# A change to a kernel

A Trainium2 kernel in raw Bass. Each change is traced through the code before it is run; then its result is given, and at the end why.

## The inputs

From the reference program:

~~~python
D_MODEL = 1024
BATCH = 1
SEQ = 256
DEPTH = 1
NORM_EPS = 1e-6
N_BRANCHES = 4
BRANCH_WIDTH = 512
D_FF = 4 * D_MODEL
Q_BLOCK = 128
DN_HEADS = 4
DN_HEAD_DIM = 128
DN_CONV = 4
DN_CHUNK = 64
MLA_HEADS = 4
MLA_Q_RANK = 256
MLA_KV_RANK = 128
MLA_NOPE = 128
MLA_ROPE = 64
MLA_V = 128
MLA_QK_DIM = MLA_NOPE + MLA_ROPE
ROPE_THETA = 10000.0
SG_GROUPS = 4
SG_GROUP_DIM = 128
SG_CHUNK = 128
FOX_HEADS = 4
FOX_HEAD_DIM = 128
IN_SPLITS = (
    3 * DN_HEADS * DN_HEAD_DIM,
    DN_HEADS * DN_HEAD_DIM,
    DN_HEADS,
    DN_HEADS,
    MLA_Q_RANK,
    MLA_KV_RANK,
    MLA_ROPE,
    SG_GROUPS * SG_GROUP_DIM,
    SG_GROUPS * SG_GROUP_DIM,
    3 * FOX_HEADS * FOX_HEAD_DIM,
    FOX_HEADS,
    N_BRANCHES * D_MODEL,
)
D_IN = sum(IN_SPLITS)
DEPTH_2 = 2
PLE_DIM = 256
N_EVEN = (DEPTH_2 + 1) // 2
N_ODD = DEPTH_2 // 2
SSD_HEADS = 16
SSD_HEAD_DIM = 64
SSD_INNER = SSD_HEADS * SSD_HEAD_DIM
SSD_GROUPS = 2
SSD_HPG = SSD_HEADS // SSD_GROUPS
SSD_STATE = 128
def setup_inputs(seed=0):
    out = dict(first_inputs(seed))
    for name, value in second_inputs(seed + 1).items():
        if name != "x":
            out[name + "_2"] = value
    return out
def setup_inputs(seed=0):
    import zlib
    import numpy as np
    out = dict(_drawn_inputs(seed))
    spreads = {}
    factors = {'mla_q_norm_g': 5.233,
     'mla_kv_norm_g': 3.37,
     'mla_qk_q_g': 5.053,
     'mla_qk_k_g': 5.242,
     'fox_q_norm_g': 4.035,
     'fox_k_norm_g': 4.323,
     'ssd_conv_b_2': 8.0,
     'ssd_d_2': 47.886,
     'ssd_norm_w_2': 200.0,
     'b_qkv_2': 8.0,
     'attn_sinks_2': 8.0,
     'b_o_2': 5.099,
     'b_ple_gate_2': 8.0,
     'dn_a_log': 32.6,
     'sg_v_norm_g': 3.476,
     'dn_dt_bias': 8.0,
     'dn_out_norm_g': 3.189}
    for name, (base, spread) in spreads.items():
        noise = np.random.default_rng([zlib.crc32(name.encode()), seed]).standard_normal(out[name].shape)
        drawn = base * np.exp(spread * noise) if base else spread * noise
        out[name] = jnp.asarray(drawn.astype(out[name].dtype))
    for name, factor in factors.items():
        out[name] = (out[name] * factor).astype(out[name].dtype)
    return out
~~~

## The kernel

This version passes the check below. Parts that the changes do not touch are left out, as marked.

~~~python
from contextlib import ExitStack
import numpy as np
import concourse.bass as bass
from concourse import mybir
F32 = mybir.dt.float32
F32R = mybir.dt.float32r
I32 = mybir.dt.int32
ACT = mybir.ActivationFunctionType
ALU = mybir.AluOpType
AX_X = mybir.AxisListType.X
P = 128
TOK = 256
NT = TOK // P
D = 1024
# ... lines 15 to 19 left out
W = 512
# ... lines 21 to 27 left out
SSD_H, SSD_D, SSD_N, SSD_G = 16, 64, 128, 2
# ... lines 29 to 41 left out
AHEAD = SPLIT - 1
# ... lines 43 to 90 left out
    for part, k0 in (("a", KD), ("b", 0)):
# ... lines 92 to 125 left out
    plan, at = {}, 0
# ... lines 127 to 156 left out
    at, cols = 0, []
# ... lines 158 to 170 left out
    out, at = {}, 0
# ... lines 172 to 175 left out
def build(nc, a, out):
# ... lines 177 to 183 left out
    with ctx:
# ... lines 185 to 192 left out
        XThi = sb("XThi", [P, KD, TOK], F32R)
        XTlo = sb("XTlo", [P, KD, TOK], F32R)
# ... lines 195 to 210 left out
        def con(name):
            at, n = C[name]
            return ct[:, at:at + n]
        ident = con("ident")
        ones = con("ones")
# ... lines 216 to 294 left out
        dtv = sb("dtv", [P, NT, SSD_H])
        da = sb("da", [P, NT, SSD_H])
        ea2 = sb("ea2", [P, SSD_H])
        acs = sb("acs", [P, 3, SSD_H])
        eac = sb("eac", [P, 2, SSD_H])
# ... lines 300 to 303 left out
        xdt = sb("xdt", [P, NT, D], where=m3a)
# ... lines 305 to 313 left out
        zz = sb("zz", [P, NT, D], where=m3)
        yd = sb("yd", [P, NT, D], where=m3)
        bmt = sb("bmt", [P, 2 * P], where=m3)
        cbm = sb("cbm", [P, 4, P], where=m3)
        em = sb("em", [P, 4, 4, P], where=m3)
        xe = sb("xe", [P, D], where=m3)
        hst = sb("hst", [P, D], where=m3)
        m3b = ExitStack()
        xbcT = sb("xbcT", [P, 12, TOK], where=m3b)
# ... lines 323 to 358 left out
        pm = ctx.enter_context(nc.psum_tensor("pm", [P, 4, BANK], F32))
# ... lines 360 to 367 left out
        S = {n: sem(n) for n in names}
# ... lines 369 to 378 left out
        def begun(name, n):
            return chunks[name][1] + n
# ... lines 381 to 440 left out
        def _(act):
            seq = [0]
            def link(ins):
                seq[0] += 1
                ins.then_inc(S["act_seq"], 1)
                act.wait_ge(S["act_seq"], seq[0])
            def fn(out_, in_, func, **k):
                return nc.scalar.activation(out_, in_, func, **k)
# ... lines 449 to 451 left out
            def high_halves(until):
                while split[0] < min(until, len(units)):
                    u = split[0]
                    w, k, nk, c0, width = units[u]
                    act.wait_ge(s_raw[u % RAW], 16 * arrived[u])
                    if u >= SPLIT:
                        act.wait_ge(S["w_used"], u - SPLIT + 1)
                    fn(whi[:, u % SPLIT, 0:nk, 0:width], raw[:, u % RAW, 0:nk, 0:width],
                       ACT.Copy).then_inc(S["w_hi"], 1)
                    split[0] += 1
# ... lines 462 to 468 left out
            def turn(name, hi, gain=None, first=0, stop=None):
                g0, n, nf = turns[name]
                for g in range(first, n if stop is None else stop):
# ... lines 472 to 474 left out
                    if gain is None:
                        fn(hi[:, 2 * g:2 * g + k, :], bank, ACT.Copy).then_inc(S["t_hi"], 1)
# ... lines 477 to 480 left out
            def turn_tile(name, hi, t):
                g0 = turns[name][0]
                for h in range(2):
# ... lines 484 to 486 left out
                    fn(hi[:, 4 * h:4 * h + 4, t * P:(t + 1) * P], bank, ACT.Copy).then_inc(S["t_hi"], 1)
# ... lines 488 to 504 left out
            fn(colA[:], pm[:, 0, 0:n_a], ACT.Copy)
            fn(colB[:], pm[:, 0, P:P + n_b], ACT.Copy).then_inc(S["cols"], 1)
# ... lines 507 to 527 left out
            fn(abc[:], accT("abc")[:, :, 0:ABC], ACT.Copy).then_inc(evac_at("abc")[0], 1)
# ... lines 529 to 536 left out
            sums = pm[:].rearrange("p a b -> p (a b)")
            link(fn(sums, sums, ACT.Ln, bias=eps6))
            logs()
            fn(sums, sums, ACT.Exp, scale=-0.5).then_inc(S["dn_rn"], 1)
            leave("z", zs[:], ACT.Silu)
            high_halves(begun("fq", 2) + AHEAD)
# ... lines 543 to 547 left out
            for j in range(2):
                fn(by_tile(d_br[diag(j)]), own(2, j), ACT.Copy)
# ... lines 550 to 553 left out
            high_halves(begun("fk", 3) + AHEAD)
            leave("fk", fx[:, :, W:2 * W])
            for s in range(6):
                for hf in range(2):
                    act.wait_ge(S["dn_t1"], 2 * s + hf + 1)
                    cols = slice(hf * TOK, (hf + 1) * TOK)
                    fn((d_t1 if s else d_x)[:, cols], pm[:, 2 * hf, 0:TOK], ACT.Copy).then_inc(S["dn_t1c"], 1)
# ... lines 561 to 565 left out
            fn(d_u, pm[:, 0:2, :].rearrange("p a b -> p (a b)"), ACT.Copy)
            fn(d_w.rearrange("p (k j s) -> p j k s", j=2, s=64), pm[:, 2:4, :].rearrange("p j (k s) -> p j k s", s=64), ACT.Copy).then_inc(S["dn_uws"], 1)
# ... lines 568 to 590 left out
            for t in range(NT):
                fn(abc[:, t, 8:8 + MLA_QR], abc[:, t, 8:8 + MLA_QR], ACT.Copy, scale=rs1[:, 24 + 2 * t:25 + 2 * t])
                last = fn(abc[:, t, 8 + MLA_QR:8 + 3 * P], abc[:, t, 8 + MLA_QR:8 + 3 * P], ACT.Copy,
                          scale=rs1[:, 25 + 2 * t:26 + 2 * t])
            last.then_inc(S["m_cn"], 1)
            high_halves(begun("gate0_0", 2) + AHEAD)
# ... lines 597 to 606 left out
            high_halves(begun("gate0_1", 3) + AHEAD)
# ... lines 608 to 615 left out
            fn(BRhi[:, branch_tiles(2), :].rearrange("p a b -> p (a b)"),
               pm[:, 0:2, :].rearrange("p a b -> p (a b)"), ACT.Copy).then_inc(S["s_hi"], 1)
# ... lines 618 to 624 left out
            for j in range(2):
                ready(f"ukv{j}")
                view = accT(f"ukv{j}").rearrange("p t (h d) -> p t h d", h=2)
                fn(mq[:, 1, :, 2 * j:2 * j + 2, 0:NOPE], view[:, :, :, 0:NOPE], ACT.Copy)
                fn(mv[:].rearrange("p t (h d) -> p t h d", h=4)[:, :, 2 * j:2 * j + 2, :],
                   view[:, :, :, NOPE:NOPE + P], ACT.Copy).then_inc(evac_at(f"ukv{j}")[0], 1)
# ... lines 631 to 633 left out
            for i in range(2):
                act.wait_ge(S["m_ss"], i + 1)
                rstd(rs[:, 8 * i:8 * i + 8], ss[:, 8 * i:8 * i + 8], QK, eps6).then_inc(S["m_rn"], 1)
                if i == 0:
                    squared(1)
                    high_halves(begun("gate2_0", 3) + AHEAD)
            gate(2, 0)
            high_halves(begun("br2_0", 0) + AHEAD)
            act.wait_ge(S["m_tn"], 1)
            fn(mT[:].rearrange("p a b -> p (a b)"), pm[:].rearrange("p a b -> p (a b)"), ACT.Copy)\
# ... lines 644 to 646 left out
            fn(mR[:].rearrange("p a b -> p (a b)"), pm[0:ROPE].rearrange("p a b -> p (a b)"), ACT.Copy)\
                .then_inc(S["m_trc"], 1)
            high_halves(begun("br2_0", 2) + AHEAD)
            act.wait_ge(S["f_t"], 1)
            for i in range(2):
                last = fn(fT[:, 4 * i:4 * i + 4, :].rearrange("p a b -> p (a b)"),
                          pm[:, 2 * i:2 * i + 2, :].rearrange("p a b -> p (a b)"), ACT.Copy,
                          scale=acol(("fox_q_norm_g", "fox_k_norm_g")[i]))
            last.then_inc(S["f_tc"], 1)
            high_halves(begun("br2_1", 1) + AHEAD)
# ... lines 657 to 666 left out
            def probabilities1(st):
                act.wait_ge(S["a_pt"], st + 1)
                fn(pT[:, st % 2], scores(st), ACT.Copy).then_inc(S["a_ptc"], 1)
            def outputs1(st):
                act.wait_ge(S["a_o"], st + 1)
                fn(heads_tiles(BRhi, st), pm[:, 2 * (st % 2), :], ACT.Copy).then_inc(S["a_hi"], 1)
            exponentials1(0)
            high_halves(begun("br2_1", 2) + AHEAD)
# ... lines 675 to 678 left out
            high_halves(begun("gate1_0", 1) + AHEAD)
            outputs1(1)
            high_halves(begun("gate1_0", 2) + AHEAD)
            exponentials1(2)
            high_halves(begun("gate1_0", 3) + AHEAD)
# ... lines 684 to 694 left out
            high_halves(begun("wo0", 1) + AHEAD)
# ... lines 696 to 709 left out
            fn(rb[:], pm[:, 0, 0:TOK], ACT.Copy).then_inc(S["r_rowc"], 1)
            for c in range(DFF // W):
# ... lines 712 to 716 left out
                fn(FFhi[:, 4 * c:4 * c + 4, :], f1s[:], ACT.Copy).then_inc(S["f1_hi"], 1)
# ... lines 718 to 725 left out
            def silu2(j):
                act.wait_ge(*evac_at(f"xbc{j}"))
                fn(xbcT[:, 4 * j:4 * j + 4, :], xbcT[:, 4 * j:4 * j + 4, :], ACT.Silu).then_inc(S["silu2"], 1)
# ... lines 729 to 731 left out
            silu2(1)
            high_halves(landed("dt") + AHEAD)
            logs()
            fn(ea2[:], headv("ssd_a_log"), ACT.Exp)
            act.wait_ge(S["dt_in"], 1)
            fn(sp_y[:], sp_y[:], ACT.Exp, scale=-1.0).then_inc(S["dt_e"], 1)
            high_halves(begun("xbc2", 2) + AHEAD)
            act.wait_ge(S["dt_done"], 1)
            fn(zz[:, :, 0:ZA], accT("dt")[:, :, SSD_H:], ACT.Silu).then_inc(evac_at("dt")[0], 1)
            high_halves(landed("xbc2") + AHEAD)
# ... lines 742 to 757 stand in the diff
                act.wait_ge(S["b_e0"], hb + 1)
                row = pm[:, row_bank(hb), :]
                fn(row, row, ACT.Exp).then_inc(S["b_e"], 1)
                if hb == 1:
                    leave("mz1", zz[:, :, ZA + ZB:D], ACT.Silu)
                    logs()
                if hb in (1, 4, 7):
                    high_halves(begun("sc0", (1, 4, 7).index(hb)) + AHEAD)
                if hb in (4, 6):
                    squares(hb // 2 - 2)
# ... lines 768 to 770 left out
            for c in range(2):
# ... lines 772 to 774 left out
                fn(BYhi[:, 8 + 4 * c:12 + 4 * c, :], accF(f"sb{c}"), ACT.Copy).then_inc(S["c_hi"], 1)
# ... lines 776 to 786 left out
            def feed_forward(i):
# ... lines 788 to 797 left out
                for c in range(-(-DFF2 // W)):
# ... lines 799 to 805 left out
                    fn(Hhi[:, 4 * c:4 * c + nf, :], fh[:, 0:nf, :], ACT.Copy).then_inc(S["h_hi"], 1)
# ... lines 807 to 815 left out
                def sigmoid(part, view):
                    act.wait_ge(S["g_x"], 2 * i + part + 1)
# ... lines 818 to 834 left out
            high_halves(begun("aq0", 2) + AHEAD)
# ... lines 836 to 848 left out
            for kv in range(AKV):
                here, there = 64 * (kv % 2), 64 * (1 - kv % 2)
                last = fn(akd[there:there + 64, kv, :], akr[here:here + 64, kv // 2, :], ACT.Copy)
# ... lines 852 to 862 left out
            def probabilities(st):
                act.wait_ge(S["a_pt"], st + 5)
                fn(wPT2[:, st % 2], scores(st), ACT.Copy).then_inc(S["a_ptc"], 1)
            def outputs(st):
                act.wait_ge(S["a_o"], st + 5)
                fn(AThi[:, st, :], pm[:, 2 * (st % 2), 0:TOK], ACT.Copy).then_inc(S["a_hi"], 1)
# ... lines 869 to 883 left out
        def _(v):
            seq = [0]
            V = nc.vector
            def link(ins):
                seq[0] += 1
                ins.then_inc(S["dve_seq"], 1)
                v.wait_ge(S["dve_seq"], seq[0])
# ... lines 891 to 905 left out
            def turn_tile(name, hi, lo, t):
                g0 = turns[name][0]
                for h in range(2):
# ... lines 909 to 911 left out
                    part = slice(4 * h, 4 * h + 4), slice(t * P, (t + 1) * P)
                    V.tensor_tensor(lo[:, part[0], part[1]], bank, hi[:, part[0], part[1]].bitcast(F32),
# ... lines 914 to 916 left out
            def variance(out_, sums, n, eps):
                return V.tensor_scalar(out_, sums, 1.0 / n, eps, ALU.mult, ALU.add)
# ... lines 919 to 922 left out
            def refine_columns(first, n):
                cols = [slice(c, c + 1) for c in range(first, first + n)]
# ... lines 925 to 966 left out
            for t in range(NT):
                last = V.tensor_scalar(ang_0[:, t], con("freq"), posf[:, t:t + 1], None, ALU.mult)
# ... lines 969 to 986 left out
            for j, name in enumerate(("dq", "dk", "dv")):
# ... lines 988 to 999 left out
                if j == 0:
                    v.wait_ge(S["s_wt"], 1)
                    V.tensor_tensor(swT[:], pm[:, 3, :].rearrange("p (g t) -> p g t", g=4),
                                    con("tri").unsqueeze(1).to_broadcast([P, 4, P]), ALU.mult)
# ... lines 1004 to 1032 left out
            sums = pm[:, 0, 0:16].rearrange("p (k h) -> p k h", h=4)
            V.tensor_copy(ncs[:], pm[:, 0, 16:24].rearrange("p (t h) -> p t h", t=NT))
            link(V.tensor_copy(gcs[:, 0:2, :], sums[:, 0:2, :]))
            V.tensor_tensor(gcs[:, 2:4, :], sums[:, 2:4, :], gcs[:, 0:2, :], ALU.subtract).then_inc(S["dn_gcs"], 1)
# ... lines 1037 to 1063 left out
            def level_mask(s):
                V.tensor_tensor(by_tile(d_mls[s % 2]), by_tile(d_lt),
                                con(f"lvl{s}").unsqueeze(1).to_broadcast([P, 8, 64]), ALU.mult).then_inc(S["dn_ml"], 1)
            level_mask(0)
            v.wait_ge(S["dn_ml"], 1)
            V.tensor_tensor(by_tile(d_y), con("identc").unsqueeze(1).to_broadcast([P, 8, 64]), by_tile(d_mls[0]),
# ... lines 1070 to 1074 left out
            for s in range(2, 6):
                for hf in range(2):
                    half = slice(hf * TOK, (hf + 1) * TOK)
                    v.wait_ge(S["dn_pq"], 2 * (s - 2) + hf + 1)
                    V.tensor_tensor(d_x[:, half], d_x[:, half], pm[:, 2 * hf + 1, 0:TOK], ALU.subtract)\
                        .then_inc(S["dn_xn"], 1)
                    V.tensor_tensor(d_y[:, half], d_y[:, half], pm[:, 2 * hf, 0:TOK], ALU.subtract)\
# ... lines 1082 to 1089 left out
            for hf in range(2):
                half = slice(hf * TOK, (hf + 1) * TOK)
                v.wait_ge(S["dn_pq"], 8 + hf + 1)
                V.tensor_tensor(d_y[:, half], d_y[:, half], pm[:, 2 * hf, 0:TOK], ALU.subtract).then_inc(S["dn_y"], 1)
# ... lines 1094 to 1159 left out
            for g in range(4):
                half = pm[:, g // 2, (g % 2) * TOK:(g % 2 + 1) * TOK].rearrange("p (n t) -> p n t", n=NT)
                last = V.scalar_tensor_tensor(out=half, in0=half, scalar=acol("sg_v_norm_g", g),
# ... lines 1163 to 1168 left out
            for h in range(4):
                row = pm[:, 2 + h // 2, (h % 2) * TOK:(h % 2) * TOK + TOK]
                V.scalar_tensor_tensor(out=fD[:, h, 0:P], in0=row[:, 0:P], scalar=ncs[:, 0, h:h + 1],
                                       in1=con("causal0"), op0=ALU.subtract, op1=ALU.add)
# ... lines 1173 to 1284 left out
            def per_head(col):
                return col.unsqueeze(col.ndim).to_broadcast(list(col.shape) + [SSD_D])
            def by_head(ap):
                return ap.rearrange("p (h d) -> p h d", d=SSD_D)
            for j in range(3):
                v.wait_ge(S["w_used"], landed(f"xbc{j}"))
                for back in range(4):
                    for f in range(4 * j, 4 * j + 4):
                        w, x = bcol("ssd_conv_w", 12 * (3 - back) + f), accF(f"xbc{j}")[:, f % 4, 0:TOK - back]
                        if back == 0:
                            last = V.tensor_scalar(xbcT[:, f, :], x, w, bcol("ssd_conv_b", f), ALU.mult, ALU.add)
                        else:
                            last = V.scalar_tensor_tensor(out=xbcT[:, f, back:], in0=x, scalar=w,
                                                          in1=xbcT[:, f, back:], op0=ALU.mult, op1=ALU.add)
# ... lines 1299 to 1301 left out
                if j == 1:
                    turn("p0", PThi, PTlo)
                    v.wait_ge(S["w_used"], landed("dt"))
                    gd = accT("dt")[:, :, 0:SSD_H]
                    link(V.tensor_tensor(gd, gd, headv("ssd_dt_bias").unsqueeze(1).to_broadcast([P, NT, SSD_H]),
# ... lines 1307 to 1311 left out
                    for t in range(NT):
                        V.tensor_tensor(by_head(yd[:, t, :]),
                                        by_head(pm[:, 2 * t:2 * t + 2, :].rearrange("p a b -> p (a b)")),
                                        per_head(headv("ssd_d")), ALU.mult)
                    v.wait_ge(S["dt_e"], 1)
                    softplus = softplus_tail(logit[:], sp_y[:], SSD_H,
                                             acc[:, chunks["dt"][0] % 2, 0, SSD_H + ZA:BANK], 0, 32)
                    V.tensor_copy(dtv[:], softplus)
                    V.scalar_tensor_tensor(out=da[:], in0=softplus, scalar=-1.0,
                                           in1=ea2[:].unsqueeze(1).to_broadcast([P, NT, SSD_H]),
                                           op0=ALU.mult, op1=ALU.mult).then_inc(S["dt_done"], 1)
            v.wait_ge(S["dt_done"], 1)
            for t in range(NT):
# ... lines 1325 to 1338 stand in the diff
            link(V.tensor_tensor(by_head(off), by_head(off), per_head(eac[:, 0, :]), ALU.mult))
            V.tensor_tensor(yd[:, 1, :], off, yd[:, 1, :], ALU.add).then_inc(S["s_yod"], 1)
            def short_input(c):
                v.wait_ge(S["w_used"], landed(f"sh{c}"))
                v.wait_ge(*evac_at(f"sc{c}"))
                gated = accF(f"sh{c}")
                link(V.tensor_tensor(gated, gated, scc[:], ALU.mult))
                for back in range(3):
                    for f in range(4):
                        w = bcol("sc_conv_w", 8 * (2 - back) + 4 * c + f)
                        x = gated[:, f, 0:TOK - back]
# ... lines 1350 to 1367 left out
            def decays(hb):
                c, first = hb // 4, 8 * (hb // 2 % 2) + 4 * (hb % 2)
                v.wait_ge(S["b_row"], hb + 1)
                for r in range(4):
                    row = pm[:, row_bank(hb), r * P:(r + 1) * P]
                    last = V.scalar_tensor_tensor(out=row, in0=row, scalar=acs[:, c, first + r:first + r + 1],
                                                  in1=con("strict"), op0=ALU.subtract, op1=ALU.mult)
                last.then_inc(S["b_e0"], 1)
            def products(hb):
                v.wait_ge(S["b_e"], hb + 1)
                if hb >= 4:
                    v.wait_ge(S["b_y"], hb - 3)
# ... lines 1380 to 1393 stand in the diff
            for hb in range(8):
# ... lines 1395 to 1402 stand in the diff
            refine_columns(0, 4)
            y4 = yd[:].rearrange("p t (g d) -> p (t g) d", g=2)
            for k in range(4):
                last = V.tensor_scalar(y4[:, k, :], y4[:, k, :], rs[:, k:k + 1], None, ALU.mult)
            last.then_inc(S["y_n"], 1)
            short_output(0)
            short_input(1)
            short_output(1)
            turn("y", BYhi[:, 0:8, :], BYlo[:, 0:8, :], lambda f: bcol("ssd_norm_w", f))
            def staged(turned, t, c):
# ... lines 1413 to 1424 left out
            def normed(n, at, turned, t):
# ... lines 1426 to 1435 left out
                for c in range(2):
                    cols = slice(c * W, (c + 1) * W)
# ... lines 1438 to 1461 left out
            def feed_forward(i):
# ... lines 1463 to 1477 left out
                def gate(part, c, t, whole=True):
                    cols = slice(c * W, (c + 1) * W)
# ... lines 1480 to 1484 left out
                    v.wait_ge(S["g_s"], 2 * i + part + 1)
# ... lines 1486 to 1489 left out
                    v.wait_ge(S["x_end"], 2 * i + part + 1)
                    if whole:
                        V.engine_nop().then_inc(evac_at(name)[0], 1)
                both = slice(0, NT)
# ... lines 1494 to 1499 left out
                else:
                    v.wait_ge(S["t_half"], 5)
                    gate(1, 1, slice(0, 1), False)
                    v.wait_ge(S["w_used"], landed("pg1_1"))
                    gate(2, 1, slice(1, 2))
# ... lines 1505 to 1548 left out
        def _(pe):
            T = nc.tensor
            def turn(name, src, first=0, stop=None):
                g0, n, nf = turns[name]
                for g in range(first, n if stop is None else stop):
                    if g0 + g >= 4:
                        pe.wait_ge(S["t_lo"], g0 + g - 3)
                    for f in range(min(2, nf - 2 * g)):
                        for t in range(NT):
                            k = 2 * g + f
                            last = T.transpose(pm[:, (g0 + g) % 4, f * TOK + t * P:f * TOK + (t + 1) * P],
                                               src[:, t, k * P:(k + 1) * P], ident)
                    last.then_inc(S["t_pe"], 1)
            def turn_tile(name, n, t):
                for h in range(2):
                    g = turns[name][0] + 2 * t + h
                    pe.wait_ge(S["xh"], 4 * n + 2 * t + h + 1)
                    for f in range(4):
                        k = 4 * h + f
                        last = T.transpose(pm[:, g % 4, f * P:(f + 1) * P], X[:, t, k * P:(k + 1) * P], ident)
# ... lines 1569 to 1576 left out
            def unit_T(name, u, hi, lo, t):
                n, first, _, kt, width, _, _ = chunks[name]
                s, tok = u % SPLIT, slice(t * P, (t + 1) * P)
# ... lines 1580 to 1587 left out
            def tiles_apart(name, hi, lo, half, between=None, apart=APART):
# ... lines 1589 to 1591 left out
                for t in range(NT):
# ... lines 1593 to 1598 left out
                    if t == 0 and half:
# ... lines 1600 to 1602 left out
            def product(name, hi, lo, start=0, stop=None, ready=None):
# ... lines 1604 to 1607 left out
                for u in range(first + start, end if stop is None else first + stop):
# ... lines 1609 to 1612 left out
                    for i in range(units[u][2]):
# ... lines 1614 to 1616 left out
                        if mode == "T":
                            for t in range(NT):
                                tok = slice(t * P, (t + 1) * P)
# ... lines 1620 to 1623 left out
                        else:
                            for f in range(width // P):
                                o = acc[:, n % 2, f // 2, (f % 2) * TOK:(f % 2 + 1) * TOK]
                                fs = slice(f * P, (f + 1) * P)
# ... lines 1628 to 1633 left out
            def mm(o, lhs, rhs, start=True, stop=True, **k):
                return T.matmul(o, lhs, rhs, start=start, stop=stop, **k)
# ... lines 1636 to 1638 left out
            T.transpose(pm[:, 3, 0:P], ident, ident).then_inc(S["eye"], 1)
            pe.wait_ge(S["r_in"], 32)
            T.transpose(pm[:, 0, 0:n_a], rowsA[0:n_a, :], ident[0:n_a, 0:n_a])
            T.transpose(pm[:, 0, P:P + n_b], rowsB[0:n_b, :], ident[0:n_b, 0:n_b]).then_inc(S["cols"], 1)
# ... lines 1643 to 1654 left out
            for g in range(4):
                last = T.transpose(pm[:, 3, g * P:(g + 1) * P], sw[:, g, :], ident)
# ... lines 1657 to 1659 left out
            def from_x(name, start=0, stop=None):
                product(name, XThi, XTlo, start, stop)
# ... lines 1662 to 1673 left out
            mm(pm[:, 0, 20:24], con("tri"), nlf[:, 1, :], start=False).then_inc(S["dn_gc"], 1)
# ... lines 1675 to 1697 left out
            for i in range(0, 1024, P):
                T.transpose(flat(i), kT[:, i:i + P], ident)
                last = T.transpose(flat(2 * BANK + i), d_v[:, i:i + P], ident)
            last.then_inc(S["dn_kv"], 1)
            from_x("fk", 3, 4)
            from_x("fv", 0, 1)
            pe.wait_ge(S["dn_vb"], 1)
            pe.wait_ge(S["dn_y1"], 1)
            def blocks(hf, bank, lhs, rhs):
                for k in range(4):
                    for j in range(2):
                        at = slice(hf * TOK + 64 * k, hf * TOK + 64 * k + 64)
                        moving = ident[diag(j), diag(j)] if rhs is None else rhs[diag(j), at]
                        last = mm(pm[diag(j), 2 * hf + bank, 64 * k:64 * k + 64], lhs[diag(j), at], moving)
# ... lines 1712 to 1714 left out
            from_x("fv", 1, 2)
            for s in range(1, 6):
# ... lines 1717 to 1728 left out
                from_x(*(("fv", s + 1, s + 2) if s < 3 else ("sv", s - 3, s - 2)))
            pe.wait_ge(S["dn_y"], 3)
            for i in range(8):
                at, cols = slice(64 * i, 64 * i + 64), slice(P * i, P * i + P)
                for j in range(2):
                    mm(flat(P * i)[diag(j)], d_y[diag(j), at], d_vb[diag(j), cols])
            for i in range(8):
                for j in range(2):
                    last = mm(pm[:, 2 + j, 64 * i:64 * i + 64], d_kbe[diag(j), P * i:P * i + P],
                              d_y[diag(j), 64 * i:64 * i + 64])
            last.then_inc(S["dn_uw"], 1)
            from_x("sv", 3, 4)
            from_x("su", 0, 1)
            for n in range(4):
                t, r = n // 2, 64 * (n % 2)
                rows = slice(r, r + 64)
# ... lines 1745 to 1747 left out
                if n:
                    pe.wait_ge(S["sc_s"], n)
                    for h in range(4):
                        last = mm(pm[rows, 0, h * P:(h + 1) * P], d_w[:, tile(h) + r:tile(h) + r + 64],
                                  d_s[:, h * P:(h + 1) * P])
                    last.then_inc(S["sc_ws"], 1)
                    from_x(*(("su", 2, 3), ("gate0_0", 0, 1), ("gate0_0", 2, 3))[n - 1])
                    for h in range(4):
                        mm(o_bank[:, h * P:(h + 1) * P], qT[:, tile(h) + r:tile(h) + r + 64],
                           d_s[:, h * P:(h + 1) * P], start=h == 0, stop=False, skip_group_check=True)
                pe.wait_ge(S["sc_vn"], n + 1)
                for h in range(4):
                    i = tile(h)
                    last = mm(o_bank[:, h * P:(h + 1) * P], d_at[rows, i // 2:i // 2 + 64], d_vn[rows, i:i + P],
                              start=n == 0 and h == 0, stop=True, skip_group_check=True)
                    if n < 3:
                        last = mm(pm[:, 3, h * P:(h + 1) * P], d_kdec[rows, i:i + P], d_vn[rows, i:i + P])
                last.then_inc(S["sc_su"], 1)
                from_x(*(("su", 1, 2), ("su", 3, 4), ("gate0_0", 1, 2), ("gate0_0", 3, 4))[n])
            from_x("gate0_1", 0, 3)
# ... lines 1768 to 1771 left out
            from_x("gate0_1", 3, 4)
            def half(name, hi, lo, u, i):
                n, first, _, kt, width, mode, _ = chunks[name]
                if u == 0 and i == 0:
                    enter(name)
                if i == 0:
                    pe.wait_ge(S["w_lo"], first + u + 1)
                at, k = (first + u) % SPLIT, UK * u + i
                wh, wl = whi[:, at, i, 0:width], wlo[:, at, i, 0:width]
                if mode == "F":
                    for f in range(width // P):
                        o = acc[:, n % 2, f // 2, (f % 2) * TOK:(f % 2 + 1) * TOK]
                        fs = slice(f * P, (f + 1) * P)
                        T.matmul(o, wh[:, fs], hi[:, k, :], start=k == 0 and f % 2 == 0, stop=False,
                                 skip_group_check=True)
                        T.matmul(o, wh[:, fs], lo[:, k, :], start=False, stop=False, skip_group_check=True)
                        last = T.matmul(o, wl[:, fs], hi[:, k, :], start=False, stop=k == kt - 1,
                                        skip_group_check=True)
                else:
                    for t in range(NT):
                        tok = slice(t * P, (t + 1) * P)
                        o = acc[:, n % 2, t, 0:width]
                        T.matmul(o, hi[:, k, tok], wh, start=k == 0 and name not in CONTINUED, stop=False)
                        T.matmul(o, hi[:, k, tok], wl, start=False, stop=False)
                        last = T.matmul(o, lo[:, k, tok], wh, start=False, stop=k == kt - 1 and name not in PARTIAL)
                if i == 1:
                    last.then_inc(S["w_used"], 1)
# ... lines 1799 to 1801 left out
            def score1(st):
# ... lines 1803 to 1806 left out
                for j in range(2):
                    h = 2 * (st % 2) + j
                    for t in range(NT):
                        o = scores(st)[:, j, P * t:P * t + P * (t + 1)]
                        n = P * (t + 1)
                        if st < 2:
                            mm(o, mT[:, h, t * P:(t + 1) * P], mT[:, 4 + h, 0:n], stop=False)
                            last = mm(o, mR[:, h, t * P:(t + 1) * P], mR[:, 4 + h, 0:n], start=False)
                        else:
                            last = mm(o, fT[:, h, t * P:(t + 1) * P], fT[:, 4 + h, 0:n])
                last.then_inc(S["a_sc"], 1)
            def transposed1(st):
                pe.wait_ge(S["a_p"], st + 1)
                for j in range(2):
                    for k in range(3):
                        last = T.transpose(scores(st)[:, j, k * P:(k + 1) * P],
                                           pS[:, st % 2, j, k * P:(k + 1) * P], ident)
                last.then_inc(S["a_pt"], 1)
            def mixed1(st):
                pe.wait_ge(S["a_ptc"], st + 1)
                for j in range(2):
# ... lines 1828 to 1831 left out
                    mm(o, values[0], pt[:, 0:2 * P], stop=False)
                    last = mm(o[:, P:TOK], values[1], pt[:, 2 * P:3 * P], start=False)
# ... lines 1834 to 1836 left out
            for g in range(4):
                for n in range(NT):
                    last = mm(pm[:, g // 2, (g % 2) * TOK + n * P:(g % 2) * TOK + (n + 1) * P],
# ... lines 1840 to 1842 left out
            for h in range(4):
                row = pm[:, 2 + h // 2, (h % 2) * TOK:(h % 2 + 1) * TOK]
                mm(row, nlf[:, 0, h:h + 1].to_broadcast([P, P]), span("tri", "ones"), stop=False)
                last = mm(row[:, P:TOK], nlf[:, 1, h:h + 1].to_broadcast([P, P]), con("tri"), start=False)
# ... lines 1847 to 1852 left out
            from_x("gate2_0")
            from_x("gate2_1")
            pe.wait_ge(S["m_rope"], 2)
            for i in range(2):
                for h in range(4):
                    for t in range(NT):
                        last = T.transpose(flat((i * 4 + h) * TOK + t * P), mq[:, i, t, h, 0:NOPE], ident)
# ... lines 1860 to 1863 left out
            for i in range(2):
                for h in range(4):
                    for t in range(NT):
                        last = T.transpose(flat((i * 4 + h) * TOK + t * P)[0:ROPE], mq[:, i, t, h, NOPE:QK], ident)
# ... lines 1868 to 1871 left out
            for k in range(8):
                for t in range(NT):
                    last = T.transpose(flat(k * TOK + t * P), fx[:, t, k * P:(k + 1) * P], ident)
# ... lines 1875 to 1880 left out
            half("gate1_0", XThi, XTlo, 0, 0)
            transposed1(0)
            half("gate1_0", XThi, XTlo, 0, 1)
            mixed1(0)
            transposed1(1)
            half("gate1_0", XThi, XTlo, 1, 0)
            mixed1(1)
            half("gate1_0", XThi, XTlo, 1, 1)
            score1(2)
            from_x("gate1_0", 2, 3)
            score1(3)
            from_x("gate1_0", 3, 4)
            half("gate1_1", XThi, XTlo, 0, 0)
            transposed1(2)
            half("gate1_1", XThi, XTlo, 0, 1)
            mixed1(2)
            transposed1(3)
            half("gate1_1", XThi, XTlo, 1, 0)
            half("gate1_1", XThi, XTlo, 1, 1)
            mixed1(3)
            from_x("gate1_1", 2, 4)
            from_branch("br1_0")
            from_branch("br1_1")
            from_x("gate3_0")
            from_x("gate3_1")
# ... lines 1906 to 1924 left out
            for t in range(NT):
                last = mm(pm[:, 0, t * P:(t + 1) * P], rs[:, t:t + 1].to_broadcast([P, P]), ident)
# ... lines 1927 to 1945 left out
            pe.wait_ge(*turned("p0")(0))
            for t in range(NT):
                for f in range(8):
                    last = T.transpose(flat(t * D + f * P), xbcT[:, f, t * P:(t + 1) * P], ident)
            last.then_inc(S["s_xs"], 1)
            product("xbc2", XThi, XTlo, 1, 4)
            from_x("mz0")
            from_x("mz1", 0, 1)
            pe.wait_ge(S["s_xd"], 2)
            pe.wait_ge(S["silu2"], 3)
# ... lines 1956 to 1970 stand in the diff
            for g in range(2):
                last = mm(pm[:, 2 + g, :], bmt[:, g * P:(g + 1) * P], xe[:, g * W:(g + 1) * W])
            last.then_inc(S["s_st"], 1)
            from_x("mz1", 3, 4)
            pe.wait_ge(S["s_stc"], 1)
            for g in range(2):
                last = mm(pm[:, 2 + g, :], xbcT[:, 10 + g, P:2 * P], hst[:, g * W:(g + 1) * W])
            last.then_inc(S["s_yo"], 1)
            def rows(hb):
                c, first = hb // 4, 8 * (hb // 2 % 2) + 4 * (hb % 2)
                if hb >= 3:
                    pe.wait_ge(S["b_m"], hb - 2)
                elif hb == 2:
                    pe.wait_ge(S["s_yod"], 1)
                for r in range(4):
                    last = mm(pm[:, row_bank(hb), r * P:(r + 1) * P],
                              da[:, c, first + r:first + r + 1].to_broadcast([P, P]), con("tri"))
                last.then_inc(S["b_row"], 1)
# ... lines 1989 to 1996 stand in the diff
                    last = mm(pm[:, 2, at:at + SSD_D], em[:, hb % 4, r, :], xdt[:, b // 2, x:x + SSD_D])
                last.then_inc(S["b_y"], 1)
            rows(0)
            rows(1)
# ... lines 2001 to 2008 stand in the diff
            from_x("sh0")
            from_x("sb0")
            from_x("sc1")
            from_x("sh1")
            from_x("sb1")
            for c in range(2):
                product(f"mo{c}a", BYhi[:, KD:], BYlo[:, KD:], ready=lambda j: (S["c_lo"], j // 2 + 1))
            pe.wait_ge(S["y_n"], 1)
            turn("y", yd)
            product("mo0b", BYhi[:, 0:KD], BYlo[:, 0:KD], ready=turned("y"))
# ... lines 2019 to 2049 left out
            def score(st):
# ... lines 2051 to 2055 left out
                for j in range(2):
                    r = slice(64 * j, 64 * j + 64)
                    keys = akr[r, kv // 2, :] if kv % 2 == j else akd[r, kv, :]
                    mm(scores(st)[:, j, 0:P], aqT[r, st, 0:P], keys[:, 0:P])
                    last = mm(scores(st)[:, j, P:3 * P], aqT[r, st, P:TOK], keys)
                last.then_inc(S["a_sc"], 1)
            def transposed(st):
                pe.wait_ge(S["a_p"], st + 5)
                for h in range(2):
                    for j in range(3):
                        last = T.transpose(scores(st)[:, h, j * P:(j + 1) * P],
                                           wS2[:, st % 2, h, j * P:(j + 1) * P], ident)
                last.then_inc(S["a_pt"], 1)
            def mixed(st):
                kv = st // 2
                pe.wait_ge(S["a_ptc"], st + 5)
                for j in range(2):
                    o = pm[64 * j:64 * j + 64, 2 * (st % 2), 0:TOK]
                    pt = wPT2[:, st % 2, j]
                    mm(o, av[:, 0, kv * AD:(kv + 1) * AD], pt[:, 0:2 * P], stop=False)
                    last = mm(o[:, P:TOK], av[:, 1, kv * AD:(kv + 1) * AD], pt[:, 2 * P:3 * P], start=False)
                last.then_inc(S["a_o"], 1)
            def query(k):
                half("aq1", XThi, XTlo, k // 2, k % 2)
            def out_tile(name, at, i):
                half(name, AThi[:, at:at + 2], ATlo[:, at:at + 2], 0, i)
            def between(st):
# ... lines 2083 to 2095 left out
                else:
                    half("ao0c", AThi[:, 4:8], ATlo[:, 4:8], 0, st - 6)
# ... lines 2098 to 2173 left out
~~~

## The check

Each version is built for the chip and then run in the instruction-level simulator with its race detector on. The run must end, and the outputs must be finite and agree with the reference within bounds. A version can fail by a data race, a semaphore race, a deadlock, NaN or inf, wrong values, a read of memory that it has not written, or a refusal by the build. The simulator fills memory that was never written with NaN and refuses most reads of bytes that still belong to an earlier tile.

## Change 1, to the kernel above

~~~diff
--- before.py
+++ after.py
@@ -742,16 +742,15 @@
             silu2(2)
             leave("mz0", zz[:, :, ZA:ZA + ZB], ACT.Silu)
             logs()
-            high_halves(begun("mz1", 1) + AHEAD)
             act.wait_ge(S["s_bt"], 1)
-            fn(bmt[:], pm[:, 1, 0:2 * P], ACT.Copy).then_inc(S["s_btc"], 1)
+            fn(bmt[:], pm[:, 3, 0:2 * P], ACT.Copy).then_inc(S["s_btc"], 1)
             act.wait_ge(S["s_acc"], 1)
             fn(eac[:], acs[:, 1:3, :], ACT.Exp).then_inc(S["s_eac"], 1)
             high_halves(begun("mz1", 3) + AHEAD)
             act.wait_ge(S["s_st"], 1)
             fn(hst[:], pm[:, 2:4, :].rearrange("p a b -> p (a b)"), ACT.Copy).then_inc(S["s_stc"], 1)
             def squares(b):
-                act.wait_ge(S["b_yd"], b + 1)
+                act.wait_ge(S["b_yd"], 2 * b + 2)
                 t, cols = b // 2, slice((b % 2) * W, (b % 2 + 1) * W)
                 return fn((xe, hst)[t][:, cols], yd[:, t, cols], ACT.Square, accum_out=ss[:, b:b + 1])
             for hb in range(8):
@@ -1325,14 +1324,16 @@
                 x = by_head(pm[:, 2 * t:2 * t + 2, :].rearrange("p a b -> p (a b)"))
                 V.tensor_tensor(by_head(xdt[:, t, :]), x, per_head(dtv[:, t, :]), ALU.mult).then_inc(S["s_xd"], 1)
             v.wait_ge(S["s_cb"], 1)
-            V.tensor_tensor(cbm[:], pm[:, 0, :].rearrange("p (k s) -> p k s", s=P),
+            V.tensor_tensor(cbm[:], pm[:, 2, :].rearrange("p (k s) -> p k s", s=P),
                             con("tri").unsqueeze(1).to_broadcast([P, 4, P]), ALU.mult)
             v.wait_ge(S["s_ac"], 1)
-            sums = pm[:, 2, 0:3 * SSD_H].rearrange("p (k h) -> p k h", k=3)
+            sums = pm[:, 3, 2 * P:2 * P + 3 * SSD_H].rearrange("p (k h) -> p k h", k=3)
             link(V.tensor_copy(acs[:, 0:2, :], sums[:, 0:2, :]))
             V.tensor_tensor(acs[:, 2, :], sums[:, 2, :], acs[:, 0, :], ALU.subtract).then_inc(S["s_acc"], 1)
             v.wait_ge(S["s_eac"], 1)
-            V.tensor_tensor(by_head(xe[:]), by_head(xdt[:, 0, :]), per_head(eac[:, 1, :]), ALU.mult)\
+            link(V.tensor_tensor(acs[:, 2, :], eac[:, 1, :], dtv[:, 0, :], ALU.mult))
+            V.tensor_tensor(by_head(xe[:]), by_head(pm[:, 0:2, :].rearrange("p a b -> p (a b)")),
+                            per_head(acs[:, 2, :]), ALU.mult)\
                 .then_inc(S["s_xe"], 1)
             v.wait_ge(S["s_yo"], 1)
             off = pm[:, 2:4, :].rearrange("p a b -> p (a b)")
@@ -1380,14 +1381,15 @@
                 V.scalar_tensor_tensor(out=em[:, hb % 4], in0=pm[:, row_bank(hb), :].rearrange("p (r s) -> p r s", s=P),
                                        scalar=1.0, in1=cbm[:, hb // 2, :].unsqueeze(1).to_broadcast([P, 4, P]),
                                        op0=ALU.min, op1=ALU.mult).then_inc(S["b_m"], 1)
-            def finished(b):
-                y = yd[:, b // 2, (b % 2) * W:(b % 2 + 1) * W]
-                v.wait_ge(S["b_y"], 2 * b + 2)
-                link(V.tensor_tensor(pm[:, 2, :], pm[:, 2, :], y, ALU.add))
+            def finished(hb):
+                at = slice((hb % 4) * TOK, (hb % 4 + 1) * TOK)
+                y, o = yd[:, hb // 4, at], pm[:, 2, (hb % 2) * TOK:(hb % 2 + 1) * TOK]
+                v.wait_ge(S["b_y"], hb + 1)
+                link(V.tensor_tensor(o, o, y, ALU.add))
                 v.wait_ge(*evac_at("dt"))
                 for c in range(2):
                     v.wait_ge(*evac_at(f"mz{c}"))
-                V.tensor_tensor(y, pm[:, 2, :], zz[:, b // 2, (b % 2) * W:(b % 2 + 1) * W], ALU.mult)\
+                V.tensor_tensor(y, o, zz[:, hb // 4, at], ALU.mult)\
                     .then_inc(S["b_yd"], 1)
             decays(0)
             decays(1)
@@ -1395,8 +1397,9 @@
                 products(hb)
                 if hb < 6:
                     decays(hb + 2)
-                if hb % 2:
-                    finished(hb // 2)
+                if hb:
+                    finished(hb - 1)
+            finished(7)
             short_input(0)
             v.wait_ge(S["y_ss"], 1)
             link(variance(rv[:, 0:4], ss[:, 0:4], W, 1e-5))
@@ -1956,15 +1959,15 @@
             for c in range(2):
                 for g in range(2):
                     k = 2 * c + g
-                    last = mm(pm[:, 0, k * P:(k + 1) * P], xbcT[:, 8 + g, c * P:(c + 1) * P],
+                    last = mm(pm[:, 2, k * P:(k + 1) * P], xbcT[:, 8 + g, c * P:(c + 1) * P],
                               xbcT[:, 10 + g, c * P:(c + 1) * P])
             last.then_inc(S["s_cb"], 1)
             for g in range(2):
-                last = T.transpose(pm[:, 1, g * P:(g + 1) * P], xbcT[:, 8 + g, 0:P], ident)
+                last = T.transpose(pm[:, 3, g * P:(g + 1) * P], xbcT[:, 8 + g, 0:P], ident)
             last.then_inc(S["s_bt"], 1)
             for c in range(2):
-                mm(pm[:, 2, c * SSD_H:(c + 1) * SSD_H], con("tri"), da[:, c, :])
-            mm(pm[:, 2, 2 * SSD_H:3 * SSD_H], ones, da[:, 0, :]).then_inc(S["s_ac"], 1)
+                mm(pm[:, 3, 2 * P + c * SSD_H:2 * P + (c + 1) * SSD_H], con("tri"), da[:, c, :])
+            mm(pm[:, 3, 2 * P + 2 * SSD_H:2 * P + 3 * SSD_H], ones, da[:, 0, :]).then_inc(S["s_ac"], 1)
             from_x("mz1", 1, 3)
             pe.wait_ge(S["s_btc"], 1)
             pe.wait_ge(S["s_xe"], 1)
@@ -1989,8 +1992,8 @@
             def heads_out(hb):
                 b, half = hb // 2, hb % 2
                 pe.wait_ge(S["b_m"], hb + 1)
-                if b and not half:
-                    pe.wait_ge(S["b_yd"], b)
+                if b:
+                    pe.wait_ge(S["b_yd"], hb - 1)
                 for r in range(4):
                     at = (4 * half + r) * SSD_D
                     x = (b % 2) * W + at
@@ -2001,8 +2004,9 @@
             from_x("sc0", 0, 1)
             rows(2)
             for hb in range(8):
-                if hb in (0, 3, 6):
-                    from_x("sc0", hb // 3 + 1, hb // 3 + 2)
+                if hb % 4:
+                    part = 2 + hb - 1 - hb // 4
+                    half("sc0", XThi, XTlo, part // 2, part % 2)
                 heads_out(hb)
                 if hb < 5:
                     rows(hb + 3)
~~~

### Trace

1. The hunks in order.
- ACT: `high_halves(begun("mz1", 1) + AHEAD)` is removed; the `bmt` copy reads bank 3 instead of bank 1.
- ACT `squares`: waits `b_yd` ≥ 2b+2.
- DVE: `cbm` reads bank 2; `sums` moves to bank 3, columns 256..303; `xe` is built from `pm[:, 0:2]` and a rewritten `acs[:, 2, :]`.
- DVE `finished`: works per `hb` on 256 columns of bank 2; called as `finished(hb - 1)`, then `finished(7)`.
- PE: `s_cb` matmuls go to bank 2, the `s_bt` transposes to bank 3 columns 0..255, the `s_ac` matmuls to bank 3 columns 256..303.
- PE `heads_out`: waits `b_yd` ≥ hb−1 for hb ≥ 2.
- PE loop: `from_x("sc0", ...)` becomes six `half` calls.

2. The removed `high_halves`. It carries the waits on `s_raw` and `w_used` and the `w_hi` increments. `begun(name, n)` is the chunk's first unit u0 plus n. The printed `high_halves(landed("xbc2") + AHEAD)` precedes it. PE compares `w_used` with `landed`, so `landed("xbc2")` is the first unit of `mz0`. Before `s_bt`, PE runs `from_x("mz0")` and `from_x("mz1", 0, 1)`, and ACT's `leave("mz0")` needs all of `mz0`. Those already had to be covered or issued inside `leave`, since the removed call stood after it. Does unit u0 of `mz1` have its high half before ACT blocks at `act.wait_ge(S["s_bt"], 1)`? With four units in `mz0` that needs AHEAD ≥ 5 or work inside `leave`/`ready`. `SPLIT` and `leave` are left out, so this stays open as a possible deadlock. After `s_eac`, `high_halves(begun("mz1", 3) + AHEAD)` catches up, and `s_bt`, `s_ac` are raised before `from_x("mz1", 1, 3)`, so no cycle arises there.

3. Banks 2 and 3 before the new PE writes. They hold the transposes of tile t = 1 (`flat(t * D + f * P)`, D = 1024 = two banks). DVE reads them for `yd` and for `xdt`, the latter with `.then_inc(S["s_xd"], 1)`. `pe.wait_ge(S["s_xd"], 2)` precedes the `s_cb` matmuls and orders the overwrite.

4. Bank 3, PE against ACT. PE issues two transposes into `pm[:, 3, 0:256]`, the last raising `s_bt` to 1. It then issues at once three matmuls into `pm[:, 3, 256:272]`, `[272:288]`, `[288:304]`, with no wait between. ACT runs `act.wait_ge(S["s_bt"], 1)` and then `fn(bmt[:], pm[:, 3, 0:2 * P], ACT.Copy)`. Is this read ordered after the three matmuls? ACT waits only on `s_bt`; its wait on `s_acc` comes after the copy. PE waits on `s_btc` only after `from_x("mz1", 1, 3)`. Nothing orders the ACT read of bank 3 with the PE writes to bank 3, all on 128 partitions. The Trainium skill, PSUM — Partial Sum Buffer, states that two engines on one bank and quadrant collide even at disjoint columns, and that guarding goes by bank, not address. In the earlier version these lived in banks 1 and 2. This is an unordered same-bank pair on every schedule.

5. Bank 3, DVE against ACT. DVE runs `v.wait_ge(S["s_ac"], 1)` and reads `sums` = `pm[:, 3, 256:304]` in `tensor_copy` and the subtract. DVE has no wait on `s_btc`. So a DVE read and the ACT read of bank 3 are also unordered, and that same page counts ScalarE read against VectorE read as a collision. This is a second conflict at the same place.

6. Bank 2 and `cbm`. DVE reads bank 2 after `s_cb` ≥ 1. The next PE write to banks 2 and 3 (`s_st`) follows `pe.wait_ge(S["s_xe"], 1)` and `s_btc`; `s_xe` is raised by a later DVE instruction than the `cbm` and `sums` reads. Ordered.

7. The new `xe`. `acs[:, 2, :]` is overwritten with `eac[:, 1, :] * dtv[:, 0, :]` after `v.wait_ge(S["s_eac"], 1)`, so ACT's read of `acs[:, 1:3, :]` is complete. `link` orders the write before the read. `decays` reads only `acs[:, c]` with c = 0, 1. Banks 0 and 1 still hold tile 0's x, since no printed PE write touches them until `rows(0)`, which follows the `s_xe` wait. One PSUM input only, so the operand is legal. The value x·dt·eac equals the old `xdt[:, 0] * eac[:, 1]` up to rounding.

8. Indices of `finished(hb)`. `heads_out(hb)` writes `at` = (4·half + r)·64: columns 0..255 for even hb, 256..511 for odd. hb = 0: `o` 0..255, `yd[:, 0, 0:256]`. hb = 3: `o` 256..511, `yd[:, 0, 768:1024]`; PE's x = 512 + 256. hb = 7: `yd[:, 1, 768:1024]`. All match. `b_yd` reaches hb+1 after `finished(hb)`; `squares(b)` needs 2b+2, the two halves of block b: b = 0 at hb = 4 needs 2, b = 1 at hb = 6 needs 4. ACT at hb = 4 has raised `b_e` to 5, DVE reaches `finished(1)` at hb = 2. At hb = 6 `finished(3)` runs in DVE trip 4. No cycle.

9. Bank 2, PE against DVE. `heads_out(1)` waits only `b_m` ≥ 2, raised by `products(1)`, and writes `pm[:, 2, 256:512]`. DVE after `products(1)` runs `decays(3)` and `finished(0)`, which waits `b_y` ≥ 1 and then reads and writes `pm[:, 2, 0:256]`. Is either ordered to the other? `heads_out(1)` has b = 0 and no `b_yd` wait; `finished(0)` does not wait for `b_y` ≥ 2. `decays(3)` waits `b_row` ≥ 4, raised by `rows(3)`, which PE issues before `heads_out(1)`. So they are unordered in one bank. For hb = 4, `heads_out(4)` waits `b_yd` ≥ 3 (`finished(2)` done, same columns), while `finished(3)` works in the other half of bank 2; `decays(6)` waits only `b_row` ≥ 7, from `rows(6)` before `heads_out(4)`. The same conflict recurs through hb = 7 against `finished(6)`. Before the change, `finished` waited for both halves and PE waited for it.

10. The `half` calls. hb = 1, 2, 3 give part 2, 3, 4; hb = 5, 6, 7 give part 5, 6, 7: units (1,0), (1,1), (2,0), (2,1), (3,0), (3,1). Units 1 to 3 are each covered once, and `w_used` rises at i = 1, three times as before. The name `half` inside `heads_out` is local to it. ACT's `high_halves` at hb = 1, 4, 7 wait on `w_used` of earlier units: at hb = 7 it needs at most `sc0` unit 1 done (until = u0+2+SPLIT−1, last unit u0+SPLIT, needing `w_used` ≥ u0+1), which PE finished long before. No cycle.

11. Weighing. The byte ranges are disjoint and the values are right, so the version could pass only if same-bank pairs went unflagged. The unordered pair in bank 3 (ACT copy to `bmt` against the `s_ac` matmuls and DVE's `sums` reads) is met first and lacks ordering on every schedule; the bank 2 pairs of step 9 follow. The deadlock of step 2 rests on lines left out and ranks lower. The forecast is a PSUM bank conflict reported as a data race.

Verdict before the run: it fails with a data race (chance of passing: 14 in 100).

### Result

The version failed with a data race.

~~~text
PsumBankConflict: PSUM bank conflict (core 0): Activation READ(pm) and the earlier PE WRITE(pm) both use PSUM bank 7, partitions 0-31, and nothing orders them: the earlier instruction is PE instruction #3571 and engine Activation is only synchronized with PE instructions through #3568.
Prior Instruction I-8988 :  PE Matmult out=[dt.float32@pm_set+1824:[[2048, 128], [1, 16]]] in=[dt.float32@da_set:[[32, 128], [1, 16]], dt.float32@ct_set+546:[[1954, 128], [1, 128]]] start_tensor_calc=True stop_tensor_calc=True tile_size=(128, 128) tile_position=(0, 0)  update:S[s_ac]++1
Current Instruction I-2623 : ACT Activation wait:S[s_bt]>=1 out=[dt.float32@bmt_set:[[256, 128], [1, 256]]] in=[dt.float32@pm_set+1536:[[2048, 128], [1, 256]], 0, 1, 0] func=ActivationFunctionType.Copy  update:S[s_btc]++1
~~~

## Trying a fix

Step 4 found it: PE #3571, raising `s_ac`, writes bank 7 (bank 3 of `pm`, likely), while the ACT copy to `bmt`, waiting on `s_bt`, is ordered only through #3568. Steps 5 and 9 name the same slip; waits must serialize each bank's users.

~~~diff
--- before.py
+++ after.py
@@ -744,4 +744,5 @@
             logs()
             act.wait_ge(S["s_bt"], 1)
+            act.wait_ge(S["s_ac"], 1)
             fn(bmt[:], pm[:, 3, 0:2 * P], ACT.Copy).then_inc(S["s_btc"], 1)
             act.wait_ge(S["s_acc"], 1)
@@ -1328,4 +1329,5 @@
                             con("tri").unsqueeze(1).to_broadcast([P, 4, P]), ALU.mult)
             v.wait_ge(S["s_ac"], 1)
+            v.wait_ge(S["s_btc"], 1)
             sums = pm[:, 3, 2 * P:2 * P + 3 * SSD_H].rearrange("p (k h) -> p k h", k=3)
             link(V.tensor_copy(acs[:, 0:2, :], sums[:, 0:2, :]))
@@ -1993,6 +1995,6 @@
                 b, half = hb // 2, hb % 2
                 pe.wait_ge(S["b_m"], hb + 1)
-                if b:
-                    pe.wait_ge(S["b_yd"], hb - 1)
+                if hb:
+                    pe.wait_ge(S["b_yd"], hb)
                 for r in range(4):
                     at = (4 * half + r) * SSD_D
~~~

`s_ac` orders the ACT copy after all three matmuls, and `s_btc` orders the DVE reads of `sums` after that copy. `b_yd` ≥ hb makes `heads_out(hb)` follow `finished(hb - 1)`, which already waits for `b_y` ≥ hb. The new risk is a deadlock, but `rows(hb + 2)` follows `heads_out(hb - 1)`, which needs only `finished(hb - 2)`, so no cycle is visible. Left-out waits on `b_yd` remain a smaller risk. Chance of passing: 88 in 100.

The patched version passed the check.

The run confirms that the waits together end the reported conflict and cause no deadlock in the simulator; no hunk was tested alone, and the patched version was not run on a chip. The patch cures the fault. It gives up the overlap of the `bmt` copy with the `s_ac` matmuls, and of `heads_out(hb)` with `finished(hb - 1)`. A `pe.wait_ge(S["s_btc"], 1)` before the `s_ac` matmuls could replace the first two waits. "needs only `finished(hb - 2)`" is false: `heads_out(hb - 1)` also waits for `b_m` ≥ hb. The conclusion stands, because `products(hb - 1)` raises `b_m` to hb before DVE reaches `decays(hb + 2)`.

## Why change 1 failed

The rule comes from the Trainium skill, PSUM — Partial Sum Buffer: two engines on one bank and quadrant collide even at disjoint columns. Before the change, the transposes and the sums stood in separate banks, 1 and 2 of `pm`, and so needed no order between them.

On a chip, by that page, an overlap raises `PSUM_COLLISION` and mostly corrupts the read (not run).

The trace in hindsight. Step 4 decided it. Step 10 overstates the need in "needs at most `sc0` unit 1 done": `w_used` ≥ u0+1 marks unit 0 of `sc0` as done; its conclusion stands. Step 2 is false in "PE compares `w_used` with `landed`": in the printed code DVE makes those waits and PE raises `w_used`; the reading of `landed` as a count of units does not change.

Step 2 rested on left-out `landed`, `leave` and `SPLIT` and on a guessed four units. Step 7 holds whatever the left-out `row_bank` gives, because `rows(0)` comes after the `s_xe` wait. The patched version keeps the removed `high_halves` out, so the doubt of step 2 is settled for the simulator. The conflicts of steps 5 and 9 hold by the code and were not reported; the patched version orders both.

To carry over. When a change packs several outputs into one PSUM bank at disjoint columns, list every engine's access to that bank and check that any two accesses by different engines to one quadrant of it are ordered, in either direction, reads against reads included. A wait for the semaphore of a reader's own columns does not order it against those users of the other columns that are not themselves ordered before that semaphore's increment.
